# A change to a kernel

A Trainium2 kernel in raw Bass. Each change is traced through the code before it is run; then its result is given, and at the end why.

## The inputs

From the reference program:

~~~python
D_MODEL = 1024
BATCH = 1
SEQ = 256
DEPTH = 1
N_META = 16
BLOCK = 128
PAD_FRONT = BLOCK - N_META
N_HEADS = 8
QK_NOPE = 64
QK_ROPE = 32
V_DIM = 64
Q_LORA = 256
KV_LORA = 128
ROPE_THETA = 10000.0
ATTN_SCALE = (QK_NOPE + QK_ROPE) ** -0.5
ATTN_WIDTH = N_HEADS * V_DIM
CONV_DIM = 512
CONV_GROUPS = 8
CONV_W = 3
MIX_WIDTH = ATTN_WIDTH + CONV_DIM
IN_COLS = Q_LORA + KV_LORA + QK_ROPE + 3 * CONV_DIM
SPLITS = [Q_LORA, Q_LORA + KV_LORA, Q_LORA + KV_LORA + QK_ROPE,
          Q_LORA + KV_LORA + QK_ROPE + CONV_DIM, Q_LORA + KV_LORA + QK_ROPE + 2 * CONV_DIM]
N_GROUPS = 4
EXPERTS_PER_GROUP = 8
N_EXPERTS = N_GROUPS * EXPERTS_PER_GROUP
TOP_K = 2
D_FF = 256
EPS = 1e-6
NEG_INF = -1e30
POOL_WIDTH = 512
POOL_WINDOWS = (2, 4, 8, 16)
N_POOL_GROUPS = len(POOL_WINDOWS)
POOL_GROUP = POOL_WIDTH // N_POOL_GROUPS
N_Q_HEADS = 8
N_KV_HEADS = 2
HEAD_DIM = 64
Q_GROUP = N_Q_HEADS // N_KV_HEADS
Q_WIDTH = N_Q_HEADS * HEAD_DIM
KV_WIDTH = N_KV_HEADS * HEAD_DIM
def setup_inputs(seed=0):
    out = dict(first_inputs(seed))
    for name, value in second_inputs(seed + 1).items():
        if name != "x":
            out[name + "_2"] = value
    return out
def setup_inputs(seed=0):
    import zlib
    import numpy as np
    out = dict(_drawn_inputs(seed))
    spreads = {}
    factors = {'b_group_router': 4.423,
     'b_expert_router': 2.716,
     'norm_mix_2': 3.51,
     'pool_scale_2': 4.219,
     'sink_2': 64.0,
     'norm_ffn_2': 8.0}
    for name, (base, spread) in spreads.items():
        noise = np.random.default_rng([zlib.crc32(name.encode()), seed]).standard_normal(out[name].shape)
        drawn = base * np.exp(spread * noise) if base else spread * noise
        out[name] = __import__('jax').numpy.asarray(drawn.astype(out[name].dtype))
    for name, factor in factors.items():
        out[name] = (out[name] * factor).astype(out[name].dtype)
    return out
~~~

## The kernel

This version passes the check below. Parts that the changes do not touch are left out, as marked.

~~~python
from contextlib import ExitStack
import concourse.bass as bass
from concourse import mybir
F32 = mybir.dt.float32
F32R = mybir.dt.float32r
I32 = mybir.dt.int32
ALU = mybir.AluOpType
ACT = mybir.ActivationFunctionType
AX = mybir.AxisListType
P = 128
D = 1024
DT = D // P
TOK = 256
NT = TOK // P
META = 16
COLS = META + TOK
EPS = 1e-6
BIG = 1e30
HEADS = 8
NOPE, ROPE, VD = 64, 32, 64
QKD = NOPE + ROPE
QL, KVL = 256, 128
ZA = QL + KVL + ROPE
CT = 512 // P
ATTN_SCALE = QKD ** -0.5
FILL = 3
GROUPS, PER_GROUP, EXPERTS, FF = 4, 8, 32, 256
CAP = 64
PAIRS = PER_GROUP // 2
# ... lines 30 to 33 left out
F2T = FF2 // P
SLOTS = 8
SLOT = 2048
# ... lines 37 to 39 left out
SPLIT1 = 12
MOE_GROUP = 3 * PER_GROUP
B2 = 22
# ... lines 43 to 59 stand in the diff
V_CONV = V_GKV + 1
V_GATT = V_CONV + 3 * CT
V_GCONV = V_GATT + CT
V_GFFN = V_GCONV + CT
V_GMIX2 = V_GFFN + DT
V_GFFN2 = V_GMIX2 + DT
V_PSC = V_GFFN2 + DT
V_RB = V_PSC + 4
V_SINK = V_RB + GROUPS + EXPERTS
V_ROUTE = V_SINK + HEADS
V_PG = V_ROUTE + DT * (GROUPS + EXPERTS)
# ... lines 71 to 77 left out
def two_blocks(nc, x, meta, consts, small, gains, positions, stream, out):
    ctx = ExitStack()
    with ctx:
        def sb(name, shape, dt=F32):
            return ctx.enter_context(nc.sbuf_tensor(name, shape, dt))
        def sem(name):
            return ctx.enter_context(nc.semaphore(name))
        ring = sb("ring", [P, SLOTS, SLOT])
        h = sb("h", [P, NT, D])
        cst = sb("cst", [P, CN])
        vec = sb("vec", [P, VN])
        gain = sb("gain", [P, D])
        stat = sb("stat", [P, 160])
        pos_i = sb("pos_i", [P, NT], I32)
# ... lines 92 to 102 left out
        w_hi = [single[:, 0:SLOT], single[:, 2 * SLOT:3 * SLOT]]
        w_lo = [single[:, SLOT:2 * SLOT], single[:, 3 * SLOT:4 * SLOT]]
# ... lines 105 to 118 left out
        ps = ctx.enter_context(nc.psum_tensor("ps", [P, 8, 512], F32))
        ident = cst[:, C_ID:C_ID + P]
        ones = cst[:, C_ONE:C_ONE + P]
# ... lines 122 to 130 left out
        zt = cut(NT + 1, ZA)
# ... lines 132 to 135 left out
        cmix = cut(2 * NT, 512)
        qtok = cut(NT, HEADS * QKD)
        qT = cut(HEADS, TOK)
        kT = cut(HEADS, COLS)
        v1 = cut(NT + 1, HEADS * VD)
        mrg = cut(CT, TOK)
        sq = xn.rearrange("p a b -> p (a b)")[:, 0:2 * CT * TOK].rearrange("p (a b) -> p a b", b=TOK)
        rt = cut(4, HEADS * ROPE // 2)
        meta_raw = mrg.rearrange("p a b -> p (a b)")[0:META, 0:D]
        x_hi, x_lo = (halved(turned[:, j, :], DT, COLS) for j in range(2))
        mrg_hi, mrg_lo = (halved(turned[:, j, :], DT, TOK) for j in range(2))
        gct = qtok.rearrange("p a b -> p (a b)")[:, 0:2 * COLS].rearrange("p (a b) -> p a b", b=COLS)
        u_t = qT.rearrange("p a b -> p (a b)")[:, 0:COLS]
# ... lines 149 to 154 stand in the diff
        tT = cut(DT, TOK)
        xg = cut(DT, PER_GROUP * CAP)
        mixb = cut(NT, D)
# ... lines 158 to 163 left out
        logit = cut(NT, GROUPS + EXPERTS)
        rankp = cut(NT, EXPERTS + PER_GROUP)
        comb = cut(NT, EXPERTS)
# ... lines 167 to 172 stand in the diff
        win = cut(2, TOK + 2 * PAD)
        dp = cut(4, TOK)
# ... lines 175 to 187 left out
        fh_hi, fh_lo = cut(4, TOK, dt=F32R), cut(4, TOK, dt=F32R)
# ... lines 189 to 191 left out
        msm, rsm = scol(4), scol(4)
        ssa, msa, rsa = scol(2), scol(2), scol(2)
        ssb, msb, rsb = scol(2), scol(2), scol(2)
        ssc, msc, rsc = scol(2), scol(2), scol(2)
        ssd, msd, rsd = scol(2), scol(2), scol(2)
        sse, mse, rse = scol(2), scol(2), scol(2)
        ssf, msf, rsf = scol(2), scol(2), scol(2)
# ... lines 199 to 213 stand in the diff
            sig_done br_ps br_sb mg_done h3_ps h3_done f_ps fsg_done fh_sum fh_high fh_done facc_ps whi_done wlo_done o2_low yp_low mg_sum mg_high att_low cm_ps cm_sb sqs_done h4_done y_done""".split()
        s = {n: sem(n) for n in names}
        def slot_ready(eng, n):
            eng.wait_ge(full[n % SLOTS], 16 * (n // SLOTS + 1))
# ... lines 218 to 224 stand in the diff
                return n % SLOTS, full[n % SLOTS], 16 * (n // SLOTS + 1)
            n = k - SPLIT1
            return place2(n), full2[n % SLOTS], 16 * (n // SLOTS + 1)
        def split_high(act, k):
            for half in range(2):
                split_high_half(act, k, half)
        def split_high_half(act, k, half):
            place, came, count = split_slot(k)
            if half == 0:
                if k >= 2:
                    act.wait_ge(split_used, k - 1)
                act.wait_ge(came, count)
            a = slice(half * D, (half + 1) * D)
            act.activation(w_hi[k % 2][:, a], ring[:, place, a], ACT.Copy).then_inc(s["whi_done"], 1)
        def split_low_half(dve, k, half):
            dve.wait_ge(s["whi_done"], 2 * k + half + 1)
            a = slice(half * D, (half + 1) * D)
            dve.tensor_tensor(w_lo[k % 2][:, a], ring[:, split_slot(k)[0], a], w_hi[k % 2][:, a].bitcast(F32), ALU.subtract
                              ).then_inc(s["wlo_done"], 1)
        def split_low(dve, k):
            for half in range(2):
                split_low_half(dve, k, half)
        def place2(n):
            return (B1 + GROUPS * MOE_GROUP + n) % SLOTS
        def two_banks(b):
            return ps[:, b:b + 2, :].rearrange("p a b -> p (a b)")
# ... lines 251 to 269 left out
        def gate_out(act, m):
            act.wait_ge(s["g_ps"], m + 1)
            act.activation(gate[:, m, :], ps[:, m % 2, :], ACT.Copy).then_inc(s["g_sb"], 1)
        def ffn_splits(m):
            at = ffn_slot(m)
            after = B2 + FFN_SLOTS if m == F2T - 1 else ffn_slot(m + 1)
# ... lines 276 to 278 left out
        TILES = [(0, META, 0), (1, P, META), (2, P, META + P)]
        block = ctx.enter_context(nc.Block())
# ... lines 281 to 288 stand in the diff
                elif n >= SLOTS:
                    sp.wait_ge(used, n - SLOTS + 1)
                sp.dma_start(ring[:, n % SLOTS, :], stream[n]).then_inc(full[n % SLOTS], 16)
            sp.wait_ge(s["rounds_done"], 1)
            rounds = sp.value_load(rounds_i[0:1, 0:1], min_val=1, max_val=GROUPS)
            with sp.Fori(0, rounds) as r:
                with sp.Fori(0, GROUPS) as g:
                    for k in range(MOE_GROUP):
                        n = B1 + k
                        sp.wait_ge(used, (r * GROUPS + g) * MOE_GROUP + (n - SLOTS + 1))
                        sp.dma_start(ring[:, n % SLOTS, :],
                                     stream[bass.ds(g * MOE_GROUP + n, 1)].rearrange("a p f -> p (a f)")
                                     ).then_inc(full[n % SLOTS], 16)
            for n in range(B2 + FFN_SLOTS):
                if n < SLOTS:
                    sp.wait_ge(used, rounds * (GROUPS * MOE_GROUP) + (B1 + n - SLOTS + 1))
                else:
                    sp.wait_ge(s["wlo_done"], 2 * (SPLIT1 + n - SLOTS + 1))
# ... lines 307 to 329 stand in the diff
                act.activation(x_hi[:, t, :], ps[:, t, 0:COLS], ACT.Copy,
                               scale=vec[:, V_GMIX + t:V_GMIX + t + 1]).then_inc(s["turn_act"], 1)
            split_high(act, 1)
            split_high(act, 2)
            for i, m, _ in TILES:
                act.wait_ge(s["z_ps"], i + 1)
                act.activation(xn[0:m, i, 0:KVL], ps[0:m, i, QL:QL + KVL], ACT.Square, accum_out=ssz[0:m, i:i + 1])
# ... lines 337 to 343 stand in the diff
                if m >= 2:
                    act.wait_ge(s["conv_done"], m - 1)
                act.activation(gct[:, m % 2, :], ps[:, conv_bank(m, 0), 0:COLS], ACT.Copy).then_inc(s["gc_sb"], 1)
                if m:
                    act.wait_ge(s["conv_done"], m)
                    act.activation(sq[:, CT + m - 1, :], mrg[:, m - 1, :], ACT.Square).then_inc(s["sq_done"], 1)
                for k in conv_splits(m):
                    split_high(act, k)
            act.wait_ge(s["conv_done"], CT)
            act.activation(sq[:, 2 * CT - 1, :], mrg[:, CT - 1, :], ACT.Square).then_inc(s["sq_done"], 1)
            act.wait_ge(s["t3_ps"], 1)
            for f in range(QL // P):
                act.activation(cqT[:, f, :], ps[:, 1, f * TOK:(f + 1) * TOK], ACT.Copy,
                               scale=vec[:, V_GQ + f:V_GQ + f + 1]).then_inc(s["c_sb"], 1)
            act.wait_ge(s["t3_ps"], 2)
            act.activation(ckvT, ps[:, 2, 0:COLS], ACT.Copy, scale=vec[:, V_GKV:V_GKV + 1]).then_inc(s["c_sb"], 1)
            for i in range(NT):
                act.wait_ge(s["q_ps"], i + 1)
                act.activation(qtok[:, i, :], two_banks(4 + 2 * i)[:, 0:HEADS * QKD], ACT.Copy).then_inc(s["q_sb"], 1)
# ... lines 363 to 368 stand in the diff
                               ACT.Copy).then_inc(s["qt_act"], 1)
            for u in range(2 * HEADS + 1):
                if u < 2 * HEADS:
                    nk = META + P if u % 2 == 0 else COLS
# ... lines 373 to 378 stand in the diff
                    full_k = P if w % 2 == 0 else 2 * P
                    act.activation(pt1[:, w % 2, 0:full_k], ps[:, 3 + w % 2, 0:full_k], ACT.Copy)
                    act.activation(pt1[0:META, w % 2, full_k:full_k + P], ps[0:META, 3 + w % 2, full_k:full_k + P],
                                   ACT.Copy).then_inc(s["pt_sb"], 1)
                    if w >= 4 and w % 4 == 0:
                        attention_out(act, w // 4 - 1)
                    if FILL <= w < FILL + 4 * NT and (w - FILL) % 2:
# ... lines 386 to 401 stand in the diff
            for i in range(NT):
                act.wait_ge(s["h1_done"], i + 1)
                act.activation(xn1[:, i, :], h[:, i, :], ACT.Square, accum_out=ssb[:, i:i + 1]).then_inc(s["ss_done"], 1)
            act.dma_start(gain[:], gains[:, 1, :]).then_inc(gain_in, 16)
            for i in range(NT):
                act.wait_ge(s["xn_done"], 1 + i + 1)
                act.activation(xh[:, i, :], xn1[:, i, :], ACT.Copy).then_inc(s["xh_done"], 1)
            for t in range(0, DT, 2):
                act.wait_ge(s["turn_ps"], 8 + t + 1)
                act.activation(tT[:, t, :], ps[:, t, 0:TOK], ACT.Copy,
                               scale=vec[:, V_GFFN + t:V_GFFN + t + 1]).then_inc(s["turn_act"], 1)
            act.wait_ge(s["route_a"], 1)
            act.activation(route[:, 1, 0:NT * GROUPS], route[:, 1, 0:NT * GROUPS], ACT.Exp).then_inc(s["route_b"], 1)
# ... lines 415 to 420 left out
            rounds = act.value_load(rounds_i[0:1, 0:1], min_val=1, max_val=GROUPS)
            with act.Fori(0, rounds) as r:
                with act.Fori(0, GROUPS) as g:
                    it = act.snap(r * GROUPS + g)
                    for t in range(0, DT, 2):
                        act.wait_ge(s["xg_ps"], it * DT + (t + 1))
                        act.activation(xg[:, t, :], ps[:, gather_bank(t), :], ACT.Copy,
                                       scale=vec[:, V_GFFN + t:V_GFFN + t + 1]).then_inc(s["xg_act"], 1)
                    for p in range(PAIRS + 1):
# ... lines 430 to 432 left out
                        if p:
                            for n in range(2):
                                act.wait_ge(s["y_ps"], it * (2 * PAIRS) + (2 * (p - 1) + n + 1))
                                act.activation(yh[:, n * 512:(n + 1) * 512], ps[:, 6 + n, :], ACT.Copy,
                                               scale=wsl[:, p - 1:p]).then_inc(s["yh_done"], 1)
                        if p < PAIRS:
                            act.wait_ge(s["ht_ps"], it * PAIRS + (p + 1))
                            act.activation(hid, ps[:, 4 + p % 2, 0:FF].rearrange("p (a b) -> p a b", b=P), ACT.Copy
# ... lines 441 to 449 stand in the diff
            act.dma_start(gain[:], gains[:, 2, :]).then_inc(gain_in, 16)
            for t in range(DT):
# ... lines 452 to 457 stand in the diff
                act.activation(zp[:, c, PAD:PAD + TOK], ps[:, c, 0:TOK], ACT.Copy).then_inc(s["z2_sb"], 1)
                if c % 2:
                    split_high(act, SPLIT1 + 2 + c // 2)
            for c in range(CT):
                act.wait_ge(s["q2_ps"], c + 1)
                act.activation(q2T[:, c, :], ps[:, 4 + c, 0:TOK], ACT.Copy, scale=HD ** -0.5).then_inc(s["q2_sb"], 1)
                if c % 2:
                    split_high(act, SPLIT1 + 4 + c // 2)
            for c in range(2):
                act.wait_ge(s["k2_ps"], c + 1)
                act.activation(k2T[:, c, :], ps[:, c, 0:TOK], ACT.Copy).then_inc(s["k2_sb"], 1)
# ... lines 469 to 471 left out
            for u in range(2 * HEADS + 1):
                if u < 2 * HEADS:
                    hd = u // 2
                    act.wait_ge(s["nm2_done"], u + 1)
                    act.activation(pm2[:, u % 3, :], pm2[:, u % 3, :], ACT.Exp, bias=nmx[:, u:u + 1],
                                   accum_out=psum_[:, u:u + 1])
# ... lines 478 to 523 left out
        def _(pool):
            steps = [0]
            def rstd(ss, ms, rs, n, done):
                pool.tensor_scalar(ms, ss, 1.0 / n, EPS, ALU.mult, ALU.add).then_inc(s["pool_step"], 1)
# ... lines 528 to 536 left out
            pool.tensor_scalar(msz[:, 0:3], ssz[:, 0:3], 1.0 / KVL, EPS, ALU.mult, ALU.add).then_inc(s["pool_step"], 1)
            pool.tensor_scalar(msz[:, 3:5], ssz[:, 3:5], 1.0 / QL, EPS, ALU.mult, ALU.add).then_inc(s["pool_step"], 1)
# ... lines 539 to 549 left out
                pool.tensor_copy(mrg_hi[:, CT + m, :], mrg[:, m, :]).then_inc(s["pool_step"], 1)
# ... lines 551 to 554 left out
            def add_squares(to, other):
                pool.tensor_tensor(sq[:, to, :], sq[:, to, :], sq[:, other, :], ALU.add).then_inc(s["sqs_done"], 1)
            for k in range(1, CT):
                if k > 1:
                    pool.wait_ge(s["sqs_done"], k - 1)
                add_squares(CT, CT + k)
            for k in range(1, CT - 1):
                pool.wait_ge(s["sq_done"], CT + k + 1)
                if k > 1:
                    pool.wait_ge(s["sqs_done"], CT - 1 + k - 1)
                add_squares(0, k)
            pool.wait_ge(s["msm_done"], 1)
            power(msm, rsm).then_inc(s["rsm_done"], 1)
            for k, (ss, ms, rs) in enumerate(((ssa, msa, rsa), (ssb, msb, rsb), (ssc, msc, rsc), (ssd, msd, rsd))):
# ... lines 569 to 574 stand in the diff
                while half < w:
                    back, ahead = (1, 0) if half == 1 else (half // 2, half // 2)
                    lo, hi = half, wide - half + 1
                    pool.tensor_tensor(win[:, k % 2, lo:hi], src[:, lo - back:hi - back],
                                       src[:, lo + ahead:hi + ahead], ALU.add).then_inc(s["pool_step"], 1)
                    steps[0] += 1
                    pool.wait_ge(s["pool_step"], steps[0])
                    src, half, k = win[:, k % 2, :], 2 * half, k + 1
                pool.tensor_tensor(dp[:, c, :], src[:, PAD:PAD + TOK], cst[:, C_CNT + c * TOK:C_CNT + (c + 1) * TOK],
                                   ALU.mult).then_inc(s["pool_step"], 1)
                steps[0] += 1
                pool.wait_ge(s["pool_step"], steps[0])
# ... lines 587 to 592 left out
        def _(dve):
            steps = [0]
            def link(ins):
                ins.then_inc(s["dve_step"], 1)
                steps[0] += 1
                dve.wait_ge(s["dve_step"], steps[0])
# ... lines 599 to 672 left out
            def q_rope(i):
                dve.wait_ge(s["q_sb"], i + 1)
                q = halves(qtok[:, i, :], QKD)
                c, sn = (tabs[:, j, (1 + i) * NR:(2 + i) * NR].unsqueeze(1).to_broadcast([P, HEADS, NR]) for j in (0, 1))
# ... lines 677 to 681 left out
            for hd in range(4, HEADS):
                k_out(hd)
            dve.wait_ge(s["qr_done"], 1)
            q_rope(1)
# ... lines 686 to 691 stand in the diff
                    dve.wait_ge(s["s_ps"], u + 1)
                    dve.scalar_tensor_tensor(pm1[:, u % 3, 0:nk], ps[:, u % 3, 0:nk], ATTN_SCALE, mask[:, COLS - nk:COLS],
                                             ALU.mult, ALU.add).then_inc(s["s_sb"], 1)
# ... lines 695 to 700 stand in the diff
                    dve.wait_ge(s["e_done"], w + 1)
                    link(dve.reciprocal(rinv[:, w:w + 1], psum_[:, w:w + 1]))
                    dve.tensor_scalar(pm1[:, w % 3, 0:nk], pm1[:, w % 3, 0:nk], rinv[:, w:w + 1], None, ALU.mult
# ... lines 704 to 727 stand in the diff
            for t in range(1, DT, 2):
                dve.wait_ge(s["turn_ps"], 8 + t + 1)
# ... lines 730 to 736 left out
            def first_max(x, k, w):
                desc = cst[:, C_DESC:C_DESC + w].unsqueeze(1).to_broadcast([P, NT, w])
# ... lines 739 to 750 left out
            dve.tensor_tensor(rt_(1, GROUPS), gl, wide(gmax, GROUPS), ALU.subtract).then_inc(s["route_a"], 1)
# ... lines 752 to 759 left out
            dve.tensor_tensor(rt_(12, 1), m2, m1, ALU.subtract).then_inc(s["route_c"], 1)
            dve.tensor_tensor(chosen, h1, h2, ALU.add).then_inc(s["chosen_done"], 1)
# ... lines 762 to 782 left out
            dve.tensor_copy(rounds_i[:], cnt[:, TOK // CAP - 1:TOK // CAP]).then_inc(s["rounds_done"], 1)
            for f in range(2):
                dve.wait_ge(s["ssg_done"], f + 1)
                dve.tensor_tensor(hs[:, f, :], sg_s[:, f, :], ps[:, 4 + f, TOK:2 * TOK], ALU.mult).then_inc(s["hs_done"], 1)
            for i in range(NT):
                dve.wait_ge(s["xh_done"], i + 1)
                dve.tensor_tensor(xl[:, i, :], xn1[:, i, :], xh[:, i, :].bitcast(F32), ALU.subtract).then_inc(s["xl_done"], 1)
# ... lines 790 to 797 left out
            rounds = dve.value_load(rounds_i[0:1, 0:1], min_val=1, max_val=GROUPS)
            with dve.Fori(0, rounds) as r:
                with dve.Fori(0, GROUPS) as g:
# ... lines 801 to 814 left out
                    dve.tensor_scalar(ahead, ahead, -float(CAP), None, ALU.add).then_inc(s["rank_step"], 1)
                    for p in range(PAIRS + 1):
# ... lines 817 to 819 left out
                        if p:
                            for n in range(2):
                                dve.wait_ge(s["yh_done"], it * (2 * PAIRS) + (2 * (p - 1) + n + 1))
                                dve.scalar_tensor_tensor(yl[:, n * 512:(n + 1) * 512], ps[:, 6 + n, :], wsl[:, p - 1:p],
                                                         yh[:, n * 512:(n + 1) * 512].bitcast(F32), ALU.mult, ALU.subtract
                                                         ).then_inc(s["yl_done"], 1)
# ... lines 826 to 847 stand in the diff
                    hd, i = u // 2, u % 2
                    dve.wait_ge(s["s2_ps"], u + 1)
                    dve.scalar_tensor_tensor(pm2[:, u % 3, :], cst[:, C_DIST + i * TOK:C_DIST + (i + 1) * TOK],
                                             -(2.0 ** (-8.0 * (hd + 1) / HEADS)), ps[:, 2 + u % 2, 0:TOK],
                                             ALU.mult, ALU.add).then_inc(s["s2_sb"], 1)
# ... lines 853 to 892 left out
            for i in range(NT):
                dve.wait_ge(s["rs_done"], 9 + i + 1)
                dve.tensor_scalar(xn2[:, i, :], h[:, i, :], rse[:, i:i + 1], None, ALU.mult).then_inc(s["xn_done"], 1)
# ... lines 896 to 899 left out
            split_low(dve, SPLIT1 + B2 + 1)
            for m in range(F2T):
# ... lines 902 to 905 left out
                dve.tensor_tensor(fh_lo[:, m % 4, :], fh[:, m % 4, :], fh_hi[:, m % 4, :].bitcast(F32), ALU.subtract
# ... lines 907 to 920 stand in the diff
                return pe.matmul(o, lhsT, rhs, start=start, stop=stop, **kw)
# ... lines 922 to 925 left out
            def triple(o, stat_hl, mov_hl, first, last_k):
                (ah, al), (bh, bl) = stat_hl, mov_hl
                begin = mm(o, ah, bh, first, False, skip_group_check=True)
                mm(o, ah, bl, False, False, skip_group_check=True)
                return begin, mm(o, al, bh, False, last_k, skip_group_check=True)
            def chunk(o, k, half, acts, frees=0):
                split_ready(k, half)
                for t in range(DT):
                    c = half * D + t * P
                    begin, last = triple(o, [w[k % 2][:, c:c + P] for w in (w_hi, w_lo)], [a[:, t] for a in acts],
                                         t == 0, t == DT - 1)
                    if t == 0 and frees:
                        begin.then_inc(split_used, frees)
                return last
            pe.wait_ge(const_in, 48)
# ... lines 941 to 945 left out
            for t in range(DT):
# ... lines 947 to 954 stand in the diff
                        last.then_inc(s["z_ps"], 1)
            for c in range(3 * CT):
                m, kind = c // 3, c % 3
                if m == 1 and kind == 2:
                    pe.wait_ge(s["z_sb"], 1)
# ... lines 960 to 962 left out
                chunk(ps[:, conv_bank(m, kind), 0:w], 2 + c // 2, c % 2, [x[:, :, lo:lo + w] for x in (x_hi, x_lo)],
                      frees=1 - c % 2).then_inc(s["conv_ps"], 1)
            pe.wait_ge(s["zn_done"], 1)
            pe.wait_ge(s["z_sb"], 3)
# ... lines 967 to 1034 left out
            def values(u):
                hd, i = u // 2, u % 2
                pe.wait_ge(s["pt_sb"], u + 1)
                if hd >= 4 and u % 4 == 0:
                    pe.wait_ge(s["sq_done"], CT + hd // 2 - 1)
                o = ps[(hd % 2) * VD:(hd % 2 + 1) * VD, 6 + (hd // 2) % 2, i * P:(i + 1) * P]
                tiles = key_tiles(i)
                for k, (m, c) in enumerate(tiles):
                    last = mm(o, v1[0:m, k, hd * VD:(hd + 1) * VD], pt1[0:m, u % 2, k * P:(k + 1) * P],
                              k == 0, k == len(tiles) - 1)
                last.then_inc(s["o_ps"], 1)
            def conv_share(j, m):
# ... lines 1047 to 1053 left out
                begin, last = triple(ps[:, 5, :], [x[:, CT + m, i * P:(i + 1) * P] for x in (mrg_hi, mrg_lo)],
# ... lines 1055 to 1059 left out
            for u in range(2 * HEADS):
                if u + 2 < 2 * HEADS:
                    scores(u + 2)
                f = u - FILL
# ... lines 1064 to 1066 left out
                elif f == 4 * NT:
                    pe.wait_ge(s["cm_sb"], 2 * NT)
                    pe.wait_ge(s["sqs_done"], CT - 1)
                    for i in range(NT):
                        last = mm(ps[:, 5, 2 * i + 1:2 * i + 2], sq[:, CT, i * P:(i + 1) * P], ones[:, 0:1], True, True)
                        if i == 0:
                            last.then_inc(split_used, 2)
# ... lines 1074 to 1087 stand in the diff
                    i, n = j // 2, j % 2
                    c = (m % 2) * D + n * 512
                    begin, last = triple(ps[:, j, :], [x[:, m, i * P:(i + 1) * P] for x in (mrg_hi, mrg_lo)],
# ... lines 1091 to 1096 stand in the diff
                for i in range(NT):
                    last = turn(ps[:, t, i * P:(i + 1) * P], xn1[:, i, t * P:(t + 1) * P])
                    if t == 0 and i == 0:
                        last.then_inc(split_used, 2)
# ... lines 1101 to 1103 left out
            W = GROUPS + EXPERTS
            for i in range(NT):
                for t in range(DT):
                    last = mm(ps[:, 6, i * W:(i + 1) * W], tT[:, t, i * P:(i + 1) * P],
# ... lines 1108 to 1294 left out
            for m in range(DT):
# ... lines 1296 to 1299 left out
                for b, src in ((0, (yp_hi, yp_lo)), (1, (at_hi, at_lo))):
                    for k in range(4):
                        c = (m % 2) * D + (4 * b + k) * P
                        begin, last = triple(ps[:, 2 + m % 4, b * TOK:(b + 1) * TOK],
# ... lines 1304 to 1308 left out
            for k in range(DT):
# ... lines 1310 to 1312 left out
                for q in range(2 * NT):
                    i, nn = q // 2, q % 2
                    c = (k % 2) * D + nn * 512
                    begin, last = triple(ps[:, (0, 1, 6, 7)[q], :], [x[:, k, i * P:(i + 1) * P] for x in (mg_hi, mg_lo)],
# ... lines 1317 to 1323 left out
            for t in range(DT):
                for i in range(NT):
                    last = turn(ps[:, t, i * P:(i + 1) * P], xn2[:, i, t * P:(t + 1) * P])
                    if t == i == 0:
                        last.then_inc(split_used, 1)
                last.then_inc(s["turn_ps"], 1)
            pe.wait_ge(s["turn_dve"], 20 + DT)
            def ffn_gate_up(m):
# ... lines 1332 to 1334 left out
                for b in range(2):
                    last = chunk(ps[:, 4 + m % 4, b * TOK:(b + 1) * TOK], SPLIT1 + n, b, (u_hi, u_lo), frees=1 if m and b == 0 else 0)
# ... lines 1337 to 1361 stand in the diff
    c[:, C_ID:C_ID + P] = np.eye(P)
    q = np.arange(P)[:, None]
    k = np.arange(P)[None, :]
    c[:, C_MASK + COLS - P:C_MASK + COLS] = np.where(k <= q, 0.0, -BIG)
# ... lines 1366 to 1381 left out
def packed(inputs):
# ... lines 1383 to 1398 left out
    gains = np.stack([over(inputs[n]) for n in ("post_mix_norm", "post_ffn_norm", "norm_final_2")], 1)
# ... lines 1400 to 1432 left out
        pair = (e // 2) % PAIRS
# ... lines 1434 to 1440 left out
    q0, k0, v0, gp0, ga0 = 512, 1024, 1152, 1280, 2304
# ... lines 1442 to 1469 left out
    small, gains = packed(inputs)
# ... lines 1471 to 1486 left out
~~~

## The check

Each version is built for the chip and then run in the instruction-level simulator with its race detector on. The run must end, and the outputs must be finite and agree with the reference within bounds. A version can fail by a data race, a semaphore race, a deadlock, NaN or inf, wrong values, a read of memory that it has not written, or a refusal by the build. The simulator fills memory that was never written with NaN and refuses most reads of bytes that still belong to an earlier tile. The race detector takes semaphore waits and drains, with what follows from them, as order. Queue order serves between TensorE's matmuls and transposes, except in the row-tile case below; on another engine it does not order a compute instruction's write after an earlier compute instruction's read, whatever the distance. It also counts as data races, when nothing orders them, two engines on one PSUM bank and 32-partition quadrant, reads included; two matmuls from different row tiles of one tiling mode into one bank and quadrant; and two Pool instructions in which different Q7 cores both read or both write the same 16 partitions, the cores being counted from each operand's start partition. A wait on an engine's compute instruction covers its earlier compute instructions. Most reads of SBUF or PSUM bytes last written under another tensor's name are refused, padding included.

## Change 1, to the kernel above

~~~diff
--- before.py
+++ after.py
@@ -43,17 +43,18 @@
 FFN_SLOTS = 3 * F2T // 2
 STREAM = B1 + GROUPS * MOE_GROUP + B2 + FFN_SLOTS
 C_ID = 0
-C_MASK = C_ID + P
+C_FREQ = C_ID + P
+C_POS = C_FREQ + ROPE // 2
+C_NHALF = C_POS + 1
+C_FIRST = C_NHALF + 1
+C_MASK = C_FIRST
 C_TRI = C_MASK + COLS
 C_ONE = C_TRI + P
 C_IOTA = C_ONE + P
 C_DESC = C_IOTA + CAP
 C_DIST = C_DESC + EXPERTS
 C_CNT = C_DIST + NT * TOK
-C_FREQ = C_CNT + 4 * TOK
-C_POS = C_FREQ + ROPE // 2
-C_NHALF = C_POS + 1
-CN = C_NHALF + 1
+CN = C_CNT + 4 * TOK
 V_GMIX = 0
 V_GQ = V_GMIX + DT
 V_GKV = V_GQ + QL // P
@@ -149,6 +150,7 @@
         cy = qT.rearrange("p a b -> p (a b)")[:, COLS:COLS + TOK]
         pm1 = work[:, zt_at:zt_at + 3 * COLS].rearrange("p (a b) -> p a b", b=COLS)
         pt1 = work[:, zt_at + 3 * COLS:zt_at + 3 * COLS + 2 * 384].rearrange("p (a b) -> p a b", b=384)
+        gmix = cmix.rearrange("p a b -> p (a b)").rearrange("p (a b) -> p a b", b=D)
         mix = qT.rearrange("p a b -> p (a b)").rearrange("p (a b) -> p a b", b=D)
         top[0] = 0
         xn1 = cut(NT, D)
@@ -167,6 +169,7 @@
         chosen = cut(NT, EXPERTS)
         wsl = cut(PAIRS)
         cnt = cut(EXPERTS)
+        squares = [xg[:, 0:2, :], xg[:, 2:4, :]]
         top[0] = 0
         xn2 = cut(NT, D)
         zp = cut(4, TOK + 2 * PAD)
@@ -199,15 +202,16 @@
         nsink = scol(HEADS)
         esink = scol(16)
         posf = scol(3)
-        x_in, const_in, gain_in, out_st = sem("x_in"), sem("const_in"), sem("gain_in"), sem("out_st")
+        x_in, x1_in, out_st = sem("x_in"), sem("x1_in"), sem("out_st")
+        const_in, const2_in, gain_in = sem("const_in"), sem("const2_in"), sem("gain_in")
         full = [sem(f"slot_full{i}") for i in range(SLOTS)]
         full2 = [sem(f"slot2_full{i}") for i in range(SLOTS)]
         used, split_used = sem("slots_used"), sem("split_used")
         names = """init ss_done rs_done xn_done turn_ps turn_act turn_dve z_ps z_sb rz_done zn_done kr_done
             conv_ps gc_sb conv_done convg_done t3_ps c_sb kr_sb q_ps q_sb kn_ps kn_sb v_ps v_sb qr_done
             qt_ps qt_act qt_dve s_ps s_sb nm_done e_done p_done pt_ps pt_sb o_ps sq_done ssm_ps msm_done
-            rsm_done mix_ps mixa_sb mix_done h1_done xh_done xl_done lg_ps route_a route_b route_c route_d
-            chosen_done rank_ps rounds_done sgu_ps ssg_done hs_done acc_open dve_step pool_step act_step
+            rsm_done mix_ps mix_done h1_done xh_done xl_done lg_ps route_a route_b route_c route_d
+            chosen_done rank_ps rounds_done sgu_ps ssg_done hs_done cms_done gmix_done gmoe_done acc_open dve_step pool_step act_step
             sin_in tab_done sel_done rank_step st_ps st_sb xg_ps xg_act xg_dve gu_ps sg_done ht_done ht_ps hid_done y_ps
             yh_done yl_done moe_done h2_done z2_ps z2_sb q2_ps q2_sb k2_ps k2_sb v2_ps v2_sb g_ps g_sb
             zpad_done dp_done yp_ps yp_sb s2_ps s2_sb nm2_done e2_done p2_done pt2_ps pt2_sb o2_ps o2_sb
@@ -218,7 +222,7 @@
         def slot2_ready(eng, n):
             eng.wait_ge(full2[n % SLOTS], 16 * (n // SLOTS + 1))
         def conv_splits(m):
-            return ((4,), (5, 6), (7,), (8, 9))[m]
+            return ((4,), (5, 6), (7,), ())[m]
         def split_slot(k):
             if k < SPLIT1:
                 n = k if k < Q_SLOT else k + 2
@@ -281,8 +285,7 @@
         @block.sync
         def _(sp):
             sp.dma_start(h[:, 0, :], x[0:P, :]).then_inc(x_in, 16)
-            sp.dma_start(h[:, 1, :], x[P:TOK, :]).then_inc(x_in, 16)
-            sp.dma_start(meta_raw, meta).then_inc(x_in, 16)
+            sp.dma_start(h[:, 1, :], x[P:TOK, :]).then_inc(x1_in, 16)
             for n in range(B1):
                 if 0 <= n - SLOTS < Q_SLOT:
                     sp.wait_ge(s["wlo_done"], 2 * (n - SLOTS + 1))
@@ -307,23 +310,28 @@
                 sp.dma_start(ring[:, place2(n), :], stream[B1 + GROUPS * MOE_GROUP + n]
                              ).then_inc(full2[n % SLOTS], 16)
             for i in range(NT):
-                sp.wait_ge(s["y_done"], i + 1)
-                sp.dma_start(out[i * P:(i + 1) * P, :], xn2[:, i, :]).then_inc(out_st, 16)
-            sp.wait_ge(out_st, 16 * NT)
+                for n in range(2):
+                    sp.wait_ge(s["y_done"], 2 * i + n + 1)
+                    sp.dma_start(out[i * P:(i + 1) * P, n * 512:(n + 1) * 512], xn2[:, i, n * 512:(n + 1) * 512]
+                                 ).then_inc(out_st, 16)
+            sp.wait_ge(out_st, 16 * 2 * NT)
         @block.scalar
         def _(act):
-            act.dma_start(cst[:], consts).then_inc(const_in, 16)
+            act.dma_start(meta_raw, meta).then_inc(x_in, 16)
+            act.dma_start(pos_i[:], positions).then_inc(const_in, 16)
+            act.dma_start(cst[:, 0:C_FIRST], consts[:, 0:C_FIRST]).then_inc(const_in, 16)
             act.dma_start(vec[:], small).then_inc(const_in, 16)
-            act.dma_start(pos_i[:], positions).then_inc(const_in, 16)
-            act.dma_start(gain[:], gains[:, 0, :]).then_inc(gain_in, 16)
-            act.wait_ge(x_in, 48)
+            act.wait_ge(x_in, 32)
             act.wait_ge(s["init"], 1)
             act.activation(xn[0:META, 0, :], meta_raw, ACT.Square, accum_out=ssx[0:META, 0:1])
             act.activation(xn[:, 1, :], h[:, 0, :], ACT.Square, accum_out=ssx[:, 1:2])
+            act.wait_ge(x1_in, 16)
             act.activation(xn[:, 2, :], h[:, 1, :], ACT.Square, accum_out=ssx[:, 2:3]).then_inc(s["ss_done"], 1)
             act.wait_ge(s["sin_in"], 1)
             act.activation(tabs[:, 1, :], tabs[:, 4, :], ACT.Sin)
             act.activation(tabs[:, 0, :], tabs[:, 5, :], ACT.Sin).then_inc(s["tab_done"], 1)
+            act.dma_start(cst[:, C_FIRST:], consts[:, C_FIRST:]).then_inc(const2_in, 16)
+            act.dma_start(gain[:], gains[:, 0, :]).then_inc(gain_in, 16)
             split_high(act, 0)
             for t in range(DT):
                 act.wait_ge(s["turn_ps"], t + 1)
@@ -337,7 +345,8 @@
                 if i:
                     act.activation(xn[0:m, i, KVL:KVL + QL], ps[0:m, i, 0:QL], ACT.Square,
                                    accum_out=ssz[0:m, 2 + i:3 + i])
-                act.activation(zt[0:m, i, :], ps[0:m, i, 0:ZA], ACT.Copy).then_inc(s["z_sb"], 1)
+                q0 = 0 if i else QL
+                act.activation(zt[0:m, i, q0:ZA], ps[0:m, i, q0:ZA], ACT.Copy).then_inc(s["z_sb"], 1)
             split_high(act, 3)
             for m in range(CT):
                 act.wait_ge(s["conv_ps"], 3 * m + 1)
@@ -363,6 +372,7 @@
             for i, m in enumerate((P, P, META)):
                 act.wait_ge(s["v_ps"], i + 1)
                 act.activation(v1[0:m, i, :], ps[0:m, 4 + i, :], ACT.Copy).then_inc(s["v_sb"], 1)
+            split_high(act, 8)
             for hp in range(0, HEADS // 2, 2):
                 act.wait_ge(s["qt_ps"], hp + 1)
                 act.activation(qT[0:QKD, 2 * hp:2 * hp + 2, :], ps[0:QKD, hp, :].rearrange("p (a b) -> p a b", b=TOK),
@@ -373,6 +383,8 @@
                     act.wait_ge(s["nm_done"], u + 1)
                     act.activation(pm1[:, u % 3, 0:nk], pm1[:, u % 3, 0:nk], ACT.Exp, bias=nmx[:, u:u + 1],
                                    accum_out=psum_[:, u:u + 1]).then_inc(s["e_done"], 1)
+                if u < 2:
+                    split_high_half(act, 9, u)
                 if u:
                     w = u - 1
                     act.wait_ge(s["pt_ps"], w + 1)
@@ -386,16 +398,11 @@
                         j = (w - FILL) // 2
                         act.wait_ge(s["cm_ps"], j + 1)
                         act.activation(cmix[:, j, :], ps[:, 5, :], ACT.Copy).then_inc(s["cm_sb"], 1)
-                    if w == FILL + 4 * NT:
-                        split_high(act, 10)
+                    if w in (FILL + 4 * NT, FILL + 4 * NT + 1):
+                        split_high_half(act, 10, w - FILL - 4 * NT)
+                    if w in (FILL + 4 * NT + 2, FILL + 4 * NT + 3):
+                        split_high_half(act, 11, w - FILL - 4 * NT - 2)
             attention_out(act, CT - 1)
-            split_high(act, 11)
-            act.wait_ge(s["rsm_done"], 1)
-            for j in range(2 * NT):
-                i, n = j // 2, j % 2
-                act.wait_ge(s["mix_ps"], j + 1)
-                act.activation(mix[:, i, n * 512:(n + 1) * 512], ps[:, j, :], ACT.Copy,
-                               scale=rsm[:, 2 * i:2 * i + 1]).then_inc(s["mixa_sb"], 1)
             for i in range(NT):
                 act.wait_ge(s["mix_done"], 2 * i + 2)
                 act.activation(xn1[:, i, :], mix[:, i, :], ACT.Square, accum_out=ssa[:, i:i + 1]).then_inc(s["ss_done"], 1)
@@ -441,9 +448,8 @@
                                            ).then_inc(s["hid_done"], 1)
             act.wait_ge(s["moe_done"], rounds * GROUPS)
             for i in range(NT):
-                act.activation(mixb[:, i, :], two_banks(2 * i), ACT.Square, accum_out=ssc[:, i:i + 1]).then_inc(s["ss_done"], 1)
-            for n in range(2):
-                split_high(act, SPLIT1 + n)
+                act.activation(squares[i], two_banks(2 * i), ACT.Square, accum_out=ssc[:, i:i + 1]).then_inc(s["ss_done"], 1)
+            split_high(act, SPLIT1)
             for i in range(NT):
                 act.wait_ge(s["h2_done"], i + 1)
                 act.activation(xn2[:, i, :], h[:, i, :], ACT.Square, accum_out=ssd[:, i:i + 1]).then_inc(s["ss_done"], 1)
@@ -452,6 +458,7 @@
                 act.wait_ge(s["turn_ps"], 16 + t + 1)
                 act.activation(u_hi[:, t, :], ps[:, t, 0:TOK], ACT.Copy,
                                scale=vec[:, V_GMIX2 + t:V_GMIX2 + t + 1]).then_inc(s["turn_act"], 1)
+            split_high(act, SPLIT1 + 1)
             act.wait_ge(s["zpad_done"], 1)
             for c in range(4):
                 act.wait_ge(s["z2_ps"], c + 1)
@@ -569,6 +576,7 @@
                 for i in range(NT):
                     pool.wait_ge(s["ss_done"], 1 + NT * k + i + 1)
                     rstd(ss[:, i:i + 1], ms[:, i:i + 1], rs[:, i:i + 1], D, s["rs_done"])
+            pool.wait_ge(const2_in, 16)
             for c, w in enumerate(POOL_WINDOWS):
                 pool.wait_ge(s["z2_sb"], c + 1)
                 src, half, k, wide = zp[:, c, :], 1, 0, TOK + 2 * PAD
@@ -686,6 +694,8 @@
             for hp in range(1, HEADS // 2, 2):
                 dve.wait_ge(s["qt_ps"], hp + 1)
                 dve.tensor_copy(qT[0:QKD, 2 * hp:2 * hp + 2, :], halves(ps[0:QKD, hp, :], TOK)).then_inc(s["qt_dve"], 1)
+            split_low(dve, 8)
+            dve.wait_ge(const2_in, 16)
             for u in range(2 * HEADS + 1):
                 if u < 2 * HEADS:
                     nk = META + P if u % 2 == 0 else COLS
@@ -695,6 +705,8 @@
                     dve.wait_ge(s["s_sb"], u + 1)
                     dve.tensor_reduce(nmx[:, u:u + 1], pm1[:, u % 3, 0:nk], AX.X, ALU.max, negate=True
                                       ).then_inc(s["nm_done"], 1)
+                if 1 <= u <= 2:
+                    split_low_half(dve, 9, u - 1)
                 if u:
                     w = u - 1
                     nk = META + P if w % 2 == 0 else COLS
@@ -704,24 +716,31 @@
                                       ).then_inc(s["p_done"], 1)
                     if w >= 5 and w % 4 == 1:
                         attention_low(dve, w // 4 - 1)
-                    if w == FILL + 4 * NT + 1:
-                        split_low(dve, 10)
+                    if w in (FILL + 4 * NT + 1, FILL + 4 * NT + 2):
+                        split_low_half(dve, 10, w - FILL - 4 * NT - 1)
+            split_low(dve, 11)
             attention_low(dve, CT - 1)
-            split_low(dve, 11)
             dve.wait_ge(s["ssm_ps"], 1)
             dve.tensor_scalar(msm, ps[:, 5, 0:4], 1.0 / 512, EPS, ALU.mult, ALU.add).then_inc(s["msm_done"], 1)
             dve.wait_ge(s["rsm_done"], 1)
             for j in range(2 * NT):
-                i, n = j // 2, j % 2
-                dve.wait_ge(s["mixa_sb"], j + 1)
-                o = mix[:, i, n * 512:(n + 1) * 512]
-                dve.scalar_tensor_tensor(o, cmix[:, j, :], rsm[:, 2 * i + 1:2 * i + 2], o, ALU.mult, ALU.add
-                                         ).then_inc(s["mix_done"], 1)
-            dve.wait_ge(gain_in, 16)
+                dve.tensor_scalar(cmix[:, j, :], cmix[:, j, :], rsm[:, 2 * (j // 2) + 1:2 * (j // 2) + 2], None, ALU.mult
+                                  ).then_inc(s["cms_done"], 1)
+            for i in range(NT):
+                for n in range(2):
+                    j = 2 * i + n
+                    dve.wait_ge(s["mix_ps"], j + 1)
+                    dve.wait_ge(s["cms_done"], j + 1)
+                    dve.scalar_tensor_tensor(mix[:, i, n * 512:(n + 1) * 512], ps[:, j, :], rsm[:, 2 * i:2 * i + 1],
+                                             cmix[:, j, :], ALU.mult, ALU.add).then_inc(s["mix_done"], 1)
+                dve.wait_ge(gain_in, 16)
+                dve.wait_ge(s["mix_done"], 2 * i + 2)
+                dve.tensor_tensor(gmix[:, i, :], mix[:, i, :], gain[:], ALU.mult).then_inc(s["gmix_done"], 1)
             for i in range(NT):
                 dve.wait_ge(s["rs_done"], 1 + i + 1)
-                link(dve.scalar_tensor_tensor(mix[:, i, :], mix[:, i, :], rsa[:, i:i + 1], gain[:], ALU.mult, ALU.mult))
-                dve.tensor_tensor(h[:, i, :], h[:, i, :], mix[:, i, :], ALU.add).then_inc(s["h1_done"], 1)
+                dve.wait_ge(s["gmix_done"], i + 1)
+                dve.scalar_tensor_tensor(h[:, i, :], gmix[:, i, :], rsa[:, i:i + 1], h[:, i, :], ALU.mult, ALU.add
+                                         ).then_inc(s["h1_done"], 1)
             for i in range(NT):
                 dve.wait_ge(s["rs_done"], 3 + i + 1)
                 dve.tensor_scalar(xn1[:, i, :], h[:, i, :], rsb[:, i:i + 1], None, ALU.mult).then_inc(s["xn_done"], 1)
@@ -826,22 +845,25 @@
                     dve.wait_ge(s["rank_step"], it + 1)
             dve.wait_ge(gain_in, 32)
             for i in range(NT):
+                dve.wait_ge(s["ss_done"], 5 + i + 1)
+                dve.tensor_tensor(mixb[:, i, :], two_banks(2 * i), gain[:], ALU.mult).then_inc(s["gmoe_done"], 1)
+            for i in range(NT):
                 dve.wait_ge(s["rs_done"], 5 + i + 1)
-                link(dve.scalar_tensor_tensor(mixb[:, i, :], two_banks(2 * i), rsc[:, i:i + 1], gain[:], ALU.mult, ALU.mult))
-                dve.tensor_tensor(h[:, i, :], h[:, i, :], mixb[:, i, :], ALU.add).then_inc(s["h2_done"], 1)
+                dve.wait_ge(s["gmoe_done"], i + 1)
+                dve.scalar_tensor_tensor(h[:, i, :], mixb[:, i, :], rsc[:, i:i + 1], h[:, i, :], ALU.mult, ALU.add
+                                         ).then_inc(s["h2_done"], 1)
             for i in range(NT):
                 dve.wait_ge(s["rs_done"], 7 + i + 1)
                 dve.tensor_scalar(xn2[:, i, :], h[:, i, :], rsd[:, i:i + 1], None, ALU.mult).then_inc(s["xn_done"], 1)
+            split_low(dve, SPLIT1)
             dve.tensor_scalar(nsink, vec[:, V_SINK:V_SINK + HEADS], -1.0, None, ALU.mult)
             dve.memset(win, 0.0)
             dve.memset(zp, 0.0).then_inc(s["zpad_done"], 1)
-            for n in range(2):
-                split_low(dve, SPLIT1 + n)
             for t in range(DT):
                 dve.wait_ge(s["turn_act"], 12 + t + 1)
                 dve.scalar_tensor_tensor(u_lo[:, t, :], ps[:, t, 0:TOK], vec[:, V_GMIX2 + t:V_GMIX2 + t + 1],
                                          u_hi[:, t, :].bitcast(F32), ALU.mult, ALU.subtract).then_inc(s["turn_dve"], 1)
-            for n in range(2, 7):
+            for n in range(1, 7):
                 split_low(dve, SPLIT1 + n)
             for u in range(2 * HEADS + 1):
                 if u < 2 * HEADS:
@@ -907,14 +929,16 @@
                                   ).then_inc(s["fh_done"], 1)
                 for n in ffn_splits(m):
                     split_low(dve, SPLIT1 + n)
-            dve.wait_ge(s["facc_ps"], 1)
-            for i in range(NT):
+            for i in range(NT):
+                dve.wait_ge(s["facc_ps"], i + 1)
                 dve.tensor_tensor(h[:, i, :], h[:, i, :], two_banks(2 * i), ALU.add).then_inc(s["h4_done"], 1)
             dve.wait_ge(gain_in, 48)
             for i in range(NT):
                 dve.wait_ge(s["rs_done"], 11 + i + 1)
-                dve.scalar_tensor_tensor(xn2[:, i, :], h[:, i, :], rsf[:, i:i + 1], gain[:], ALU.mult, ALU.mult
-                                         ).then_inc(s["y_done"], 1)
+                for n in range(2):
+                    a = slice(n * 512, (n + 1) * 512)
+                    dve.scalar_tensor_tensor(xn2[:, i, a], h[:, i, a], rsf[:, i:i + 1], gain[:, a], ALU.mult, ALU.mult
+                                             ).then_inc(s["y_done"], 1)
         @block.tensor
         def _(pe):
             def mm(o, lhsT, rhs, start, stop, **kw):
@@ -947,8 +971,9 @@
                 split_ready(t // 4, (t % 4) * ZA // D if t % 4 < 2 else 1)
                 pe.wait_ge(s["turn_dve"], max(t + 1, 3))
                 for i, m, c in TILES:
-                    w = [a[t // 4][:, (t % 4) * ZA:(t % 4 + 1) * ZA] for a in (w_hi, w_lo)]
-                    begin, last = triple(ps[0:m, i, 0:ZA], [x[:, t, c:c + m] for x in (x_hi, x_lo)], w, t == 0, t == DT - 1)
+                    q0 = 0 if i else QL
+                    w = [a[t // 4][:, (t % 4) * ZA + q0:(t % 4 + 1) * ZA] for a in (w_hi, w_lo)]
+                    begin, last = triple(ps[0:m, i, q0:ZA], [x[:, t, c:c + m] for x in (x_hi, x_lo)], w, t == 0, t == DT - 1)
                     if t == 4 and i == 0:
                         begin.then_inc(split_used, 1)
                     if t == DT - 1:
@@ -1074,14 +1099,7 @@
                 turn_probs(u)
                 if u:
                     values(u - 1)
-            values(2 * HEADS - 1)
-            pe.wait_ge(s["sq_done"], 2 * CT)
-            pe.wait_ge(s["sqs_done"], 2 * CT - 3)
-            for i in range(NT):
-                mm(ps[:, 5, 2 * i:2 * i + 1], sq[:, 0, i * P:(i + 1) * P], ones[:, 0:1], True, False)
-                last = mm(ps[:, 5, 2 * i:2 * i + 1], sq[:, CT - 1, i * P:(i + 1) * P], ones[:, 0:1], False, True)
-            last.then_inc(s["ssm_ps"], 1)
-            for m in range(CT):
+            def mix_share(m):
                 split_ready(10 + m // 2, m % 2)
                 pe.wait_ge(s["att_low"], m + 1)
                 for j in range(2 * NT):
@@ -1091,6 +1109,16 @@
                                          [w[m // 2][:, c:c + 512] for w in (w_hi, w_lo)], m == 0, m == CT - 1)
                     if m == CT - 1:
                         last.then_inc(s["mix_ps"], 1)
+            values(2 * HEADS - 1)
+            for m in range(CT - 1):
+                mix_share(m)
+            pe.wait_ge(s["sq_done"], 2 * CT)
+            pe.wait_ge(s["sqs_done"], 2 * CT - 3)
+            for i in range(NT):
+                mm(ps[:, 5, 2 * i:2 * i + 1], sq[:, 0, i * P:(i + 1) * P], ones[:, 0:1], True, False)
+                last = mm(ps[:, 5, 2 * i:2 * i + 1], sq[:, CT - 1, i * P:(i + 1) * P], ones[:, 0:1], False, True)
+            last.then_inc(s["ssm_ps"], 1)
+            mix_share(CT - 1)
             pe.wait_ge(s["mix_done"], 2 * NT)
             pe.wait_ge(s["xn_done"], 1 + NT)
             for t in range(DT):
@@ -1337,25 +1365,28 @@
                 last.then_inc(s["f_ps"], 1)
             def ffn_down(i2):
                 n = B2 + 4 + 3 * i2 if i2 < F2T // 2 - 1 else B2 + FFN_SLOTS - 1
-                for m in (2 * i2, 2 * i2 + 1):
+                pair = (2 * i2, 2 * i2 + 1)
+                steps = [(m, q) for m in pair for q in range(2 * NT)]
+                if i2 == F2T // 2 - 1:
+                    steps = [(m, 2 * i + nn) for i in range(NT) for m in pair for nn in range(2)]
+                for k, (m, q) in enumerate(steps):
                     split_ready(SPLIT1 + n, m % 2)
                     pe.wait_ge(s["fh_done"], m + 1)
-                    for q in range(2 * NT):
-                        i, nn = q // 2, q % 2
-                        c = (m % 2) * D + nn * 512
-                        begin, last = triple(ps[:, q, :], [x[:, m % 4, i * P:(i + 1) * P] for x in (fh_hi, fh_lo)],
-                                             [w[n % 2][:, c:c + 512] for w in (w_hi, w_lo)], m == 0, m == F2T - 1)
-                        if m % 2 == 0 and q == 0:
-                            begin.then_inc(split_used, 1)
-                return last
+                    i, nn = q // 2, q % 2
+                    c = (m % 2) * D + nn * 512
+                    begin, last = triple(ps[:, q, :], [x[:, m % 4, i * P:(i + 1) * P] for x in (fh_hi, fh_lo)],
+                                         [w[n % 2][:, c:c + 512] for w in (w_hi, w_lo)], m == 0, m == F2T - 1)
+                    if k == 0:
+                        begin.then_inc(split_used, 1)
+                    if m == F2T - 1 and nn:
+                        last.then_inc(s["facc_ps"], 1)
             ffn_gate_up(0)
             ffn_gate_up(1)
             for i2 in range(F2T // 2):
                 if i2 < F2T // 2 - 1:
                     ffn_gate_up(2 * i2 + 2)
                     ffn_gate_up(2 * i2 + 3)
-                last = ffn_down(i2)
-            last.then_inc(s["facc_ps"], 1)
+                ffn_down(i2)
 def shape_constants():
     import numpy as np
     c = np.zeros((P, CN), np.float32)
~~~

### Trace

1. Hunks in order.
- Constants: `C_FREQ`, `C_POS`, `C_NHALF` move to columns 128 to 145; `C_FIRST`=146; `CN` unchanged.
- New views `gmix` (over `cmix`) and `squares` (over `xg[:, 0:4]`).
- Semaphores: `x1_in`, `const2_in`, `cms_done`, `gmix_done`, `gmoe_done` added, `mixa_sb` removed; `conv_splits(3)` is empty.
- Loads: meta goes to the ACT queue, the constants in two parts, the first gain later. The store becomes four halves.
- z: the meta tile drops its 256 q columns (bank 0).
- Splits 8 to 11, 12 and 13 move, some by halves.
- Mix: ACT's evacuation is gone; DVE scales `cmix`, reads banks 0 to 3, forms `gmix`, then h1.
- Mixture-of-experts tail: ACT squares go to `squares`; DVE forms `mixb` before rstd.
- Pool and DVE wait on `const2_in`.
- PE: `mix_share` 0 to 2 before the bank 5 sums; last `ffn_down` row-tile first, `facc_ps` counts to 2.

2. Start-up. `x_in` gets 16 from h0 and 16 from meta; the wait is 32, the full total, so no partial sum can meet it. `x1_in` 16 precedes the read of `h[:, 1, :]`. `const_in` gets 16 from each of positions, `cst[:, 0:C_FIRST]` and `vec`: 48, which `pe.wait_ge(const_in, 48)` still needs. The identity is columns 0 to 127, inside part one, as are `C_FREQ`, `C_POS` and `C_NHALF`.

3. Who reads columns from 146 on before part two lands? The mask is first used by DVE in the scores loop, behind `dve.wait_ge(const2_in, 16)`. `ones` on PE is read at f=8 (u=11), after PE has issued `turn_probs(10)`, which depends on `p_done` from that DVE loop. `C_DESC` on DVE is later. `C_CNT` on Pool is behind its own wait. The DMA writing part two touches no column of part one, so it races with no identity read. Closed for the printed reads.

4. z. For i=0, q0=256 and both operands have 160 columns: `w` from `(t % 4) * ZA + q0`, output `ps[0:16, 0, 256:416]`. ACT reads QL:QL+KVL and copies 256:416, all written. Does anything read the meta tile's q columns? The q statistics exist only for i of 1 and 2 (`msz[:, 3:5]`), and `cqT` holds 256 tokens. The normalising lines are left out. `begin` at t=4, i=0 still adds 1.

5. Split 8 and 9. `split_used` is 1 after z; chunks 2 to 7 add one each, giving 7. Split 8 needs 7, split 9 needs 8. Could half 9,0 at ACT u=0 wait on an increment that PE makes only in `conv_share` at u=3, which would close a cycle? Before the change split 9 stood in `conv_splits(3)`, ahead of ACT's t3 copies, so in a kernel that finishes the eighth increment cannot depend on ACT work after that point. Then it cannot depend on the scores either. Closed. DVE at u=1 takes half 9,0 (`whi_done` 19), at u=2 half 9,1 (20); ACT produces them after exp 0 and exp 1, and neither needs a later DVE instruction. PE first needs 8 and 9 from u=3 on.

6. Split 10 and 11. PE's f=8 block at u=11 waits `cm_sb` 4, set by ACT at w=10, then adds 2, giving 10. ACT splits half 10,0 at w=11, 10,1 at w=12, 11,0 at w=13, 11,1 at w=14; they need 9 and 10. ACT w=11 waits `pt_ps` 12, from PE u=11 after that block. DVE takes 10,0 at w=12 (u=13) and 10,1 at w=13, after the `p_done` that ACT needs. Split 11 low follows the loop. The largest w is 15, so every branch is reached once. No cycle.

7. `mix_share(0)` writes banks 0 to 3 before the `sq_done` waits. `values(15)` waits `pt_sb` 16, so ACT's bank 3 and 4 reads are over. DVE's score reads of banks 0 to 2 precede the `p_done` that PE waited for. ACT's last attention tile reads bank 7. No collision. Bank 5: each column's group opens and closes before the next one's start, so the clearing rule the Trainium skill gives for PSUM harms nothing.

8. DVE mix. `cmix` writes by ACT reach DVE through `cm_sb`, PE and `ssm_ps`. `cms_done` j+1 and `mix_ps` j+1 precede the read of bank j; the instruction has one PSUM tensor, which the Trainium skill's PSUM page allows. The qT bytes under `mix` were last read by PE scores, before `mix_ps`. `gmix[:, 0]` overwrites cmix 0 and 1 after `mix_done` 2, which covers their readers; for i=1 the count is 4.

9. `gmix` lives until `h1_done`. ACT's square writes `xn1` meanwhile. `xn1` starts at offset 0, and `sq` takes 2048 columns out of `xn`; `cmix` is cut after `zt`. The line cutting `xn` is left out, though its three rows of 1024 fit ahead. PE's `sq` reads precede `mix_ps`, then `mix_done`, so the square cannot beat them. The other later tiles wait on `xn_done` after h1. The gain reload follows `h1_done` 2, itself after `gmix_done` 2.

10. Mixture tail. `squares[0]` is [P,2,512] and its source is [P,1024]. Both hold 1024 elements in the same order; the Trainium skill does not say that ranks must agree, and the builder's view is unknown. PE's `xg` reads lie behind `moe_done`. DVE waits `ss_done` 6, then 7 (1+4+1 and 1+4+2), so ACT has left banks 0,1 and then 2,3. The pair DVE on 0,1 and ACT on 2,3 does not collide. `gmoe_done` precedes each h2; gain reload three follows h2.

11. Splits 12 and 13. Twelve needs `split_used` 11; `xn1`'s first transpose raised 10 to 12. DVE's own wait in split 12 is on `whi_done`, which ACT raises before it waits for h2. Thirteen follows ACT's u_hi copies, and DVE's `range(1, 7)` follows u_lo. ACT's `zpad_done` wait is met by a DVE memset before u_lo. No cycle. DVE's memsets come after `ss_done` 7, hence after the squares.

12. Last `ffn_down`: steps are i=0 (m,0),(m,1),(m+1,0),(m+1,1), then i=1 likewise. `facc_ps` rises after bank 1 and after bank 3. DVE adds banks 0,1 while PE writes 2,3. One split increment remains, at k=0. ACT's final squares may now start before PE ends; their scratch is left out. It cannot be judged.

13. Store. `y_done` reaches 4; the waits are 1 to 4, and each covers earlier DVE writes; `out_st` is 64 for four DMAs. Closed.

14. No printed line yields a fault. The riskiest new access is `gmix` over `cmix`, closed by `dve.wait_ge(s["mix_done"], 2 * i + 2)`. Left open are the rank of `squares` and the unseen scratch of the last squares. The forecast is a pass.

Verdict before the run: it passes the check (chance of passing: 77 in 100).

### Result

The version passed the check.

## Why change 1 passed

A near version failed with a data race:

~~~text
PsumBankConflict: PSUM bank conflict (core 0): Activation READ(ps) and the earlier DVE READ(ps) both use PSUM bank 0, partitions 0-31, and nothing orders them: the earlier instruction is DVE instruction #328 and engine Activation is only synchronized with DVE instructions through #327.
Prior Instruction I-2094 : DVE TensorTensor wait:S[moe_done]>=R[DVE_tmp_2091] out=[dt.float32@work_49_set+8192:[[17408, 128], [1, 1024]]] in=[dt.float32@ps_set:[[4096, 128], [1, 1024]], dt.float32@gain_set:[[1024, 128], [1, 1024]]] op=AluOpType.mult  update:S[gmoe_done]++1
[cut]
~~~

From that version to this one:

~~~diff
--- before.py
+++ after.py
@@ -170,5 +170,5 @@
         wsl = cut(PAIRS)
         cnt = cut(EXPERTS)
-        squares = xg[:, 0:2, :]
+        squares = [xg[:, 0:2, :], xg[:, 2:4, :]]
         top[0] = 0
         xn2 = cut(NT, D)
@@ -449,5 +449,5 @@
             act.wait_ge(s["moe_done"], rounds * GROUPS)
             for i in range(NT):
-                act.activation(squares, two_banks(2 * i), ACT.Square, accum_out=ssc[:, i:i + 1]).then_inc(s["ss_done"], 1)
+                act.activation(squares[i], two_banks(2 * i), ACT.Square, accum_out=ssc[:, i:i + 1]).then_inc(s["ss_done"], 1)
             split_high(act, SPLIT1)
             for i in range(NT):
@@ -845,6 +845,6 @@
                     dve.wait_ge(s["rank_step"], it + 1)
             dve.wait_ge(gain_in, 32)
-            dve.wait_ge(s["moe_done"], rounds * GROUPS)
-            for i in range(NT):
+            for i in range(NT):
+                dve.wait_ge(s["ss_done"], 5 + i + 1)
                 dve.tensor_tensor(mixb[:, i, :], two_banks(2 * i), gain[:], ALU.mult).then_inc(s["gmoe_done"], 1)
             for i in range(NT):
~~~

The tightest place is the tail after the experts, where ACT and DVE both read banks 0 to 3. ACT squares `two_banks(2 * i)`; DVE multiplies the same banks by `gain`. In this version `dve.wait_ge(s["ss_done"], 5 + i + 1)` waits for 6, then 7: one increment from the first norm and two each from `ssa` and `ssb` make five, so 6 means ACT has left banks 0 and 1, and 7 means banks 2 and 3.

The near version replaced that wait by `moe_done`, which ACT also waits for, so both engines could start together. Its message names an ACT read of bank 0 and the earlier DVE `TensorTensor` with `wait:S[moe_done]`, and says nothing orders them. The rule stands in the check's text and on the Trainium skill's PSUM page: two engines may not use one bank and quadrant at once, reads against reads included.

The same difference gives each square its own two of the eight rows of `xg`. The near version wrote one `squares` twice from ACT. The message does not speak of that pair, so what this edit was for is not shown.

While DVE reads banks 0 and 1, ACT may read 2 and 3, which are different banks.

On a chip. No chip run of this version is shown, and a pass in the simulator leaves that open.

The trace in hindsight. The forecast was right. Step 10 decided it: waits of 6 and 7, from `1+4+1` and `1+4+2`, recount correctly, and they are the line the near version lacked. Step 14 ranked `gmix` over `cmix` as riskiest, while the near version broke in the tail; that ranking is a judgement.

Step 5 argued from the earlier kernel finishing, since the body of `conv_share` is left out. Step 9 rests on the unseen cut of `xn`, and step 12 left the last squares' scratch open. The pass settles these for the simulator, and the doubt in step 10 whether the ranks of `squares[i]` and `two_banks` must agree.

To carry over. When a second engine is made to read a PSUM bank earlier, check that its wait counts the other engine's read of that bank, not only the matmul's end; two reads collide too.
